# A change to a kernel

A Trainium2 kernel in raw Bass. Each change is traced through the code before it is run; then its result is given, and at the end why.

## The inputs

From the reference program:

~~~python
D_MODEL = 1024
BATCH = 1
SEQ = 2048
DEPTH = 1
HEAD_DIM = 64
D_DIFF = D_MODEL // 2
D_DIL = D_MODEL - D_DIFF
DIFF_V_DIM = 2 * HEAD_DIM
N_HEADS_DIFF = D_DIFF // DIFF_V_DIM
N_HEADS_DIL = D_DIL // HEAD_DIM
D_MIX = D_DIFF + D_DIL
D_IN = 3 * D_DIFF + 3 * D_DIL
DIL_PATTERNS = ((128, 1), (512, 4), (2048, 16))
DIL_BLOCK = 64
Q_BLOCK = 128
D_FF = 4 * D_MODEL
D_PLE = 256
ROPE_THETA = 10000.0
NORM_EPS = 1e-6
SUBLN_EPS = 1e-5
NEG_INF = -1e30
kernel_name = "hybrid_diffattn_dilated_encoder_layer"
_drawn_inputs = setup_inputs
def setup_inputs(seed: int = 0) -> dict:
    key = jax.random.key(seed)
    ks = jax.random.split(key, 20)
    f32 = jnp.float32
    nrm = lambda k, shape, s: jax.random.normal(k, shape, f32) * s
    gain = lambda k, shape: 1.0 + 0.05 * jax.random.normal(k, shape, f32)
    return {
        "x": jax.random.normal(ks[0], (BATCH, SEQ, D_MODEL), f32),
        "p": jax.random.normal(ks[1], (DEPTH, BATCH, SEQ, D_PLE), f32),
        "w_in": nrm(ks[2], (DEPTH, D_MODEL, D_IN), D_MODEL ** -0.5),
        "w_out": nrm(ks[3], (DEPTH, D_MIX, D_MODEL), D_MIX ** -0.5),
        "g_mix": gain(ks[4], (DEPTH, D_MODEL)),
        "lambda_q1": nrm(ks[5], (DEPTH, HEAD_DIM), 0.1),
        "lambda_k1": nrm(ks[6], (DEPTH, HEAD_DIM), 0.1),
        "lambda_q2": nrm(ks[7], (DEPTH, HEAD_DIM), 0.1),
        "lambda_k2": nrm(ks[8], (DEPTH, HEAD_DIM), 0.1),
        "g_subln": gain(ks[9], (DEPTH, DIFF_V_DIM)),
        "g_mlp": gain(ks[10], (DEPTH, D_MODEL)),
        "w_up": nrm(ks[11], (DEPTH, D_MODEL, D_FF), D_MODEL ** -0.5),
        "w_down": nrm(ks[12], (DEPTH, D_FF, D_MODEL), 0.5 * D_FF ** -0.5),
        "g_ple": gain(ks[13], (DEPTH, D_MODEL)),
        "w_ple_gate": nrm(ks[14], (DEPTH, D_MODEL, D_MODEL), D_MODEL ** -0.5),
        "w_ple_proj": nrm(ks[15], (DEPTH, D_PLE, D_MODEL), D_PLE ** -0.5),
        "g_final": gain(ks[16], (D_MODEL,)),
    }
def setup_inputs(seed=0):
    import zlib
    import numpy as np
    out = dict(_drawn_inputs(seed))
    spreads = {}
    factors = {'lambda_q1': 8.0, 'lambda_k2': 3.149, 'g_ple': 7.338}
    for name, (base, spread) in spreads.items():
        noise = np.random.default_rng([zlib.crc32(name.encode()), seed]).standard_normal(out[name].shape)
        drawn = base * np.exp(spread * noise) if base else spread * noise
        out[name] = __import__('jax').numpy.asarray(drawn.astype(out[name].dtype))
    for name, factor in factors.items():
        out[name] = (out[name] * factor).astype(out[name].dtype)
    return out
~~~

## The kernel

This version passes the check below. Parts that the changes do not touch are left out, as marked.

~~~python
from collections import namedtuple
from contextlib import ExitStack
import numpy as np
import concourse.bass as bass
from concourse import mybir
P = 128
SEQ = 2048
DM = 1024
TILES = SEQ // P
PAIRS = TILES // 2
KC = DM // P
HD = 64
GROUP = 512
MAPS = GROUP // HD
D_FF = 4 * DM
D_PLE = 256
NORM_EPS = 1e-6
SUBLN_EPS = 1e-5
SCALE = HD ** -0.5
NEG = -1e30
PATTERNS = ((128, 1), (512, 4), (2048, 16))
RADIUS = 64
LAM_INIT = 0.8 - 0.6 * 1.0
START = 24
ALU = mybir.AluOpType
ACT = mybir.ActivationFunctionType
F32 = mybir.dt.float32
F32R = mybir.dt.float32r
AX = mybir.AxisListType
class Kit:
    def __init__(self, nc, dram):
        self.nc, self.dram, self.sems = nc, dram, []
    def sem(self, name):
        self.sems.append(self.nc.alloc_semaphore(name=name))
        return self.sems[-1]
    def sem_pair(self, name):
        return [self.sem(f"{name}{i}") for i in range(2)]
# ... lines 38 to 46 left out
KB = 1024
FIXED = 3584
# ... lines 49 to 73 left out
    def before(self):
        return Tile(self.q, self.j, 0) if self.s else Tile(self.q - 1, self.j - 1, 1)
# ... lines 76 to 81 left out
def project_phase(kit, block, fixed):
    nc, D = kit.nc, kit.dram
    PW = 2 * P
    V_PAIRS = ((0, 0), (0, 1), (1, 0))
    LAST_V = (1, 1)
    QK_PAIRS = tuple((kind, pair, g) for kind in range(2) for pair in range(2) for g in range(2))
    NV, NQ = len(V_PAIRS), len(QK_PAIRS)
    LAST = NV + NQ
    V_UNITS = NV * TILES
    BLOCKS = SEQ // GROUP
    QK_UNITS = NQ * BLOCKS
    QK_END = V_UNITS + 2 * QK_UNITS
    X_SLOTS, BANKS = 5, 4
    with ExitStack() as mem:
        ps = lambda name, shape: mem.enter_context(nc.psum_tensor("a_" + name, shape, F32))
# ... lines 97 to 116 left out
        def x(t):
            return x_homes[t % X_SLOTS]
# ... lines 119 to 127 left out
        acc_done = kit.sem("a_acc")
        v_done = kit.sem("a_v")
        prod_done, rope_done, rope_hi, rope_lo = (kit.sem("a_" + s) for s in ("prod", "rope", "rope_hi", "rope_lo"))
        def is_v(n):
            return n < NV or n == LAST
        def v_pair(n):
            return V_PAIRS[n] if n < NV else LAST_V
        def v_count(n, t):
            return (n if n < NV else NV) * TILES + t
        def unit(n, t):
            return n * TILES + t if n < NV else QK_END + t
# ... lines 139 to 146 left out
        def by_chunk(w, n):
            return w[n % 2].rearrange("p (c x) -> p c x", c=KC)
        def by_half(w, n):
            return w[n % 2].rearrange("p (h c x) -> p h c x", h=2, c=KC)
# ... lines 151 to 156 left out
        def factor(i):
            return (SCALE, 1.0)[QK_PAIRS[i // BLOCKS][2]]
        def done_by(n):
            return (n + 1) * TILES if n < NV else V_UNITS + (n + 1 - NV) * BLOCKS * 2
# ... lines 161 to 166 left out
        if True:
# ... lines 168 to 336 left out
            def _(pool):
                def root(t):
                    v = slice(t % X_SLOTS, t % X_SLOTS + 1)
                    pool.wait_ge(ssq_done, t + 1)
                    nc.gpsimd.tensor_scalar(mean[:, v], ssq[:, v], 1.0 / DM, NORM_EPS,
                                            ALU.mult, ALU.add).then_inc(mean_done, 1)
                    pool.wait_ge(mean_done, t + 1)
                    if t >= X_SLOTS:
                        pool.wait_ge(xn_done, t - X_SLOTS + 1)
                    nc.gpsimd.tensor_tensor(rstd[:, v], mean[:, v], half[:], ALU.pow).then_inc(rstd_done, 1)
                def split_w(n):
                    for k in range(2):
                        pool.wait_ge(w_hi_done, 2 * n + k + 1)
                        lo_view, raw = split_views(w_lo, n, k)
                        nc.gpsimd.tensor_tensor(lo_view, raw, split_views(w_hi, n, k)[0].bitcast(F32),
                                                ALU.subtract).then_inc(w_lo_done, 1)
                def rope(i):
                    for ab in range(2):
                        pool.wait_ge(prod_done, 4 * i + 2 * ab + 2)
                        nc.gpsimd.tensor_tensor(prod[:, 2 * ab], prod[:, 2 * ab], prod[:, 2 * ab + 1],
                                                (ALU.subtract, ALU.add)[ab]).then_inc(rope_done, 1)
                nc.gpsimd.memset(half[:], -0.5).then_inc(half_set, 1)
                pool.wait_ge(half_set, 1)
                root(0)
                root(1)
                split_w(0)
                root(2)
                split_w(1)
                for t in range(3, TILES):
                    root(t)
                for n in range(2, NV + 1):
                    split_w(n)
                for n in range(NV, NV + NQ):
                    for b in range(BLOCKS):
                        rope((n - NV) * BLOCKS + b)
                        if b == 1:
                            split_w(n + 1)
            @block.tensor
            def _(pe):
                def turn(t):
                    pe.wait_ge(xn_done, t + 1)
                    for b in range(2):
                        if t:
                            pe.wait_ge(lo_done, 2 * t - 1 + b)
                        for c in range(4):
                            ins = nc.tensor.transpose(turned[:, b, c * P:(c + 1) * P],
                                                      x(t)[:, (4 * b + c) * P:(4 * b + c + 1) * P], ident[:])
                        ins.then_inc(turned_done, 1)
                def bank_free(u):
                    b = u - BANKS
                    if 0 <= b < V_UNITS:
                        pe.wait_ge(v_done, b + 1)
                    elif V_UNITS <= b < QK_END:
                        pe.wait_ge(prod_done, 4 * ((b - V_UNITS) // 2) + 3 + (b - V_UNITS) % 2)
                    elif b >= QK_END:
                        pe.wait_ge(v_done, V_UNITS + b - QK_END + 1)
                def values(n, t):
                    u = unit(n, t)
                    pe.wait_ge(w_lo_done, 2 * n + 2)
                    if n == 0:
                        pe.wait_ge(lo_done, 2 * t + 2)
                    bank_free(u)
                    toks = slice(t * P, (t + 1) * P)
                    for c in range(KC):
                        ins = matmul3(nc, acc[:, u % BANKS, :PW], xt_hi[:, c, toks], xt_lo[:, c, toks],
                                      by_chunk(w_hi, n)[:, c], by_chunk(w_lo, n)[:, c], c == 0, c == KC - 1)
                    ins.then_inc(acc_done, 1)
                def project(n, b):
                    pe.wait_ge(w_lo_done, 2 * n + 2)
                    cols = slice(b * GROUP, (b + 1) * GROUP)
                    for ab in range(2):
                        u = V_UNITS + ((n - NV) * BLOCKS + b) * 2 + ab
                        bank_free(u)
                        for c in range(KC):
                            ins = matmul3(nc, acc[:, u % BANKS], by_half(w_hi, n)[:, ab, c], by_half(w_lo, n)[:, ab, c],
                                          xt_hi[:, c, cols], xt_lo[:, c, cols], c == 0, c == KC - 1)
                        ins.then_inc(acc_done, 1)
                pe.wait_ge(const_in, 32)
                turn(0)
                for n in range(NV):
                    for t in range(TILES):
                        if n == 0 and t + 1 < TILES:
                            turn(t + 1)
                        values(n, t)
                for n in range(NV, LAST):
                    for b in range(BLOCKS):
                        project(n, b)
                for t in range(TILES):
                    values(LAST, t)
        def store_last(sp, t):
            store_v(sp, LAST, t)
        def wait_qk_stored(sp):
            for k in range(4):
                sp.wait_ge(stored[k], 16 * (V_UNITS // 4 + QK_UNITS))
        def wait_all_stored(sp):
            for k in range(4):
                sp.wait_ge(stored[k], 16 * (V_UNITS // 4 + QK_UNITS + TILES // 4))
        def wait_qk_buffers(sp):
            sp.wait_ge(acc_done, QK_END)
            sp.wait_ge(prod_done, 4 * QK_UNITS)
            sp.wait_ge(rope_lo, 2 * QK_UNITS)
            sp.wait_ge(w_lo_done, 2 * (LAST + 1))
        def wait_products(eng):
            eng.wait_ge(acc_done, QK_END + TILES)
        def wait_banks(pe):
            pe.wait_ge(v_done, V_UNITS + TILES)
        def wait_constants(dve):
            dve.wait_ge(lam_done, 1)
            dve.wait_ge(gain_done, 1)
    return Projected(store_last, wait_qk_stored, wait_all_stored, wait_qk_buffers, wait_products, wait_banks,
                     wait_constants)
Differed = namedtuple("Differed", "sync_rest pool_rest wait_head2 wait_values wait_results wait_stored")
def differential_phase(kit, block, fixed, project):
    nc, D = kit.nc, kit.dram
    HEADS, VD, KT = MAPS // 2, 2 * HD, SEQ // P
    HALF = SEQ // 2
    STEPS = HEADS * TILES
    UNITS = tuple((m, f) for m in range(2) for f in range(2))
    QT = 4 * P
    RING = 3
    SPLIT = 50
    with ExitStack() as mem:
        ps = lambda name, shape: mem.enter_context(nc.psum_tensor("c_" + name, shape, F32))
        sb = Places(nc, "c_", FIXED)
        kt_hi, kt_lo, v = [None, None], [None, None], [None, None]
        kt_hi[0], kt_lo[0] = sb("kt_hi0", [P, 2, SEQ], F32R), sb("kt_lo0", [P, 2, SEQ], F32R)
        v[0] = sb("v0", [P, KT, VD])
        qs = sb("qs", [P, 2, 2, QT], F32R)
        kt_hi[1], kt_lo[1] = sb("kt_hi1", [P, 2, SEQ], F32R), sb("kt_lo1", [P, 2, SEQ], F32R)
        v[1] = sb("v1", [P, KT, VD])
        e = sb("e", [P, 2, 2, SEQ])
        a_row = sb("a_row", [P, 2, SEQ])
        at = sb("at", [P, 2, KT, P])
        neg_half = sb("neg_half", [P, 2, 2])
        neg_max = sb("neg_max", [P, 2, 2])
        sums = sb("sums", [P, 2, 2, 2])
        den = sb("den", [P, 4, 2])
        rec = sb("rec", [P, 1])
        coef = sb("coef", [P, 1])
        o = sb("o", [P, 2, VD])
        o_junk = sb("o_junk", [P, VD])
        ssq = sb("ssq", [P, 2])
        eps = sb("eps", [P, 1])
        mean = sb("mean", [P, 1])
        rstd = sb("rstd", [P, 2])
        out = sb("out", [P, 2, VD])
        assert sb.next <= FIXED + 158 * KB
        ident, half, gain, neg_lam = fixed.ident, fixed.half, fixed.gain, fixed.neg_lam
        turned = ps("turned", [P, 512])
        pv = ps("pv", [P, 512])
        scores = ps("scores", [P, 2 * RING, 512])
        k_in, q_in, stored, v_in = (kit.sem_pair("c_" + s) for s in ("k_in", "q_in", "stored", "v_in"))
        names = "scored halved negmax exp den rec coef a a_turned at pv o ssq eps mean rstd out"
        S = {name: kit.sem("c_" + name) for name in names.split()}
        def bank(n, u):
            b = (4 * n + u + 1) % RING
            return scores[:, 2 * b:2 * b + 2].rearrange("p b k -> p (b k)")
        def rows(g, h, ab, u):
            return D["qkt"][0, g, h // 2, ab, u, h % 2 * HD:h % 2 * HD + HD].rearrange("(m d) s -> d m s", d=32)
        def load_q(sp, m):
            if m >= 2:
                sp.wait_ge(S["scored"], 4 * 4 * (m - 1))
            for k in range(4):
                sp.dma_start(qs[32 * k:32 * k + 32, m % 2].bitcast(F32),
                             rows(0, m // 4, k % 2, k // 2)[:, :, m % 4 * QT:m % 4 * QT + QT]
                             ).then_inc(q_in[m % 2], 16)
        def load_k(sp, h):
            if h >= 2:
                sp.wait_ge(S["scored"], 4 * TILES * (h - 1))
            for u, kt in enumerate((kt_hi, kt_lo)):
                for k in range(4):
                    sp.dma_start(kt[h % 2][32 * k:32 * k + 32].bitcast(F32),
                                 rows(1, h, k % 2, u)).then_inc(k_in[h % 2], 16)
        def load_v(sp, h):
            if h >= 2:
                sp.wait_ge(S["pv"], 4 * TILES * (h - 1))
            sp.dma_start(v[h % 2][:], D["vd"][:, h * VD:(h + 1) * VD].rearrange("(t p) d -> p t d", p=P)
                         ).then_inc(v_in[h % 2], 16)
        def store(sp, n):
            h, t = n // TILES, n % TILES
            sp.wait_ge(S["out"], n + 1)
            sp.dma_start(D["od"][t * P:(t + 1) * P, h * VD:(h + 1) * VD], out[:, n % 2]).then_inc(stored[n % 2], 16)
        def sync_steps(sp, steps):
            for n in steps:
                if n % 4 == 2 and n // 4 + 2 < STEPS // 4:
                    load_q(sp, n // 4 + 2)
                if n >= 3:
                    store(sp, n - 3)
                if n % TILES == 4 and n >= TILES and n // TILES + 1 < HEADS:
                    load_k(sp, n // TILES + 1)
                    load_v(sp, n // TILES + 1)
        def root(pool, n):
            s, first = n % 2, den[:, n % 4, 0:1]
            pool.wait_ge(S["den"], n + 1)
            pool.wait_ge(S["mean"], n)
            nc.gpsimd.tensor_scalar(eps[:], first, first, SUBLN_EPS, ALU.mult, ALU.mult).then_inc(S["eps"], 1)
            pool.wait_ge(S["eps"], n + 1)
            pool.wait_ge(S["ssq"], n + 1)
            pool.wait_ge(S["rstd"], n)
            nc.gpsimd.tensor_scalar(mean[:], ssq[:, s:s + 1], 1.0 / VD, eps[:],
                                    ALU.mult, ALU.add).then_inc(S["mean"], 1)
            pool.wait_ge(S["mean"], n + 1)
            if n >= 2:
                pool.wait_ge(S["out"], n - 1)
            nc.gpsimd.tensor_tensor(rstd[:, s:s + 1], mean[:], half[:], ALU.pow).then_inc(S["rstd"], 1)
        if True:
            @block.sync
            def _(sp):
                project.wait_qk_buffers(sp)
                project.wait_qk_stored(sp)
                load_q(sp, 0)
                load_k(sp, 0)
                load_v(sp, 0)
                load_q(sp, 1)
                for t in range(TILES):
                    project.store_last(sp, t)
                project.wait_all_stored(sp)
                project.wait_products(sp)
                load_k(sp, 1)
                load_v(sp, 1)
                sync_steps(sp, range(SPLIT))
            @block.scalar
            def _(act):
                def exp(n, u):
                    m, f = UNITS[u]
                    act.wait_ge(S["negmax"], 2 * n + m + 1)
                    if n >= 2:
                        act.wait_ge(S["a"], 2 * (n - 2) + f + 1)
                    nc.scalar.activation(e[:, n % 2, m, f * HALF:(f + 1) * HALF], bank(n, u),
                                         ACT.Exp, bias=neg_max[:, n % 2, m:m + 1],
                                         accum_out=sums[:, n % 2, m, f:f + 1]).then_inc(S["exp"], 1)
                def a_copy(n, g):
                    act.wait_ge(S["a_turned"], n * 4 + g + 1)
                    if n >= 2:
                        act.wait_ge(S["pv"], 4 * (n - 2) + g + 1)
                    nc.scalar.copy(at[:, n % 2, 4 * g:4 * g + 4].rearrange("p c t -> p (c t)"), turned[:]).then_inc(S["at"], 1)
                def o_copy(n):
                    act.wait_ge(S["pv"], 4 * n + 4)
                    if n >= 2:
                        act.wait_ge(S["out"], n - 1)
                    nc.scalar.copy(o[:, n % 2], pv[:, :VD]).then_inc(S["o"], 1)
                def square(n):
                    act.wait_ge(S["o"], n + 1)
                    act.wait_ge(S["ssq"], n)
                    if n >= 2:
                        act.wait_ge(S["mean"], n - 1)
                    nc.scalar.activation(o_junk[:], o[:, n % 2], ACT.Square,
                                         accum_out=ssq[:, n % 2:n % 2 + 1]).then_inc(S["ssq"], 1)
                for n in range(-2, STEPS + 2):
                    for q in range(4):
                        k, u = (n + 1, q + 2) if q < 2 else (n + 2, q - 2)
                        if q == 0 and n >= 2:
                            o_copy(n - 2)
                        if 0 <= k < STEPS:
                            exp(k, u)
                        if 0 <= n < STEPS:
                            a_copy(n, q)
                        if q == 1 and n >= 2:
                            square(n - 2)
            @block.vector
            def _(dve):
                def maximum(n, u):
                    m, f = UNITS[u]
                    dve.wait_ge(S["scored"], 4 * n + u + 1)
                    if n:
                        dve.wait_ge(S["negmax"], 2 * n + m - 1)
                    nc.vector.tensor_reduce(neg_half[:, m, f:f + 1], bank(n, u),
                                            AX.X, ALU.max, negate=True).then_inc(S["halved"], 1)
                def whole(n, m):
                    dve.wait_ge(S["halved"], 4 * n + 2 * m + 2)
                    if n >= 2:
                        dve.wait_ge(S["exp"], 4 * (n - 2) + 2 * m + 2)
                    nc.vector.tensor_tensor(neg_max[:, n % 2, m:m + 1], neg_half[:, m, 0:1], neg_half[:, m, 1:2],
                                            ALU.min).then_inc(S["negmax"], 1)
                def denominators(n):
                    dve.wait_ge(S["exp"], 4 * n + 4)
                    if n >= 4:
                        dve.wait_ge(S["eps"], n - 3)
                    nc.vector.tensor_tensor(den[:, n % 4], sums[:, n % 2, :, 0], sums[:, n % 2, :, 1],
                                            ALU.add).then_inc(S["den"], 1)
                def reciprocal(n):
                    dve.wait_ge(S["den"], n + 1)
                    dve.wait_ge(S["coef"], n)
                    nc.vector.reciprocal(rec[:], den[:, n % 4, 1:2]).then_inc(S["rec"], 1)
                def coefficient(n):
                    dve.wait_ge(S["rec"], n + 1)
                    dve.wait_ge(S["a"], 2 * n)
                    nc.vector.tensor_scalar(coef[:], den[:, n % 4, 0:1], neg_lam[:], rec[:],
                                            ALU.mult, ALU.mult).then_inc(S["coef"], 1)
                def combine(n, f):
                    s, cols = n % 2, slice(f * HALF, (f + 1) * HALF)
                    dve.wait_ge(S["coef"], n + 1)
                    if n >= 2:
                        dve.wait_ge(S["a_turned"], 4 * (n - 2) + 2 * f + 2)
                    nc.vector.scalar_tensor_tensor(out=a_row[:, s, cols], in0=e[:, s, 1, cols], scalar=coef[:],
                                                   in1=e[:, s, 0, cols], op0=ALU.mult, op1=ALU.add).then_inc(S["a"], 1)
                def result(n):
                    s = n % 2
                    dve.wait_ge(S["rstd"], n + 1)
                    if n >= 2:
                        dve.wait_ge(stored[s], n // 2 * 16)
                    nc.vector.scalar_tensor_tensor(out=out[:, s], in0=o[:, s], scalar=rstd[:, s:s + 1],
                                                   in1=gain[:], op0=ALU.mult, op1=ALU.mult).then_inc(S["out"], 1)
                project.wait_constants(dve)
                for n in range(-2, STEPS + 2):
                    for q in range(4):
                        if n + 2 < STEPS:
                            maximum(n + 2, q)
                        if q == 0 and 0 <= n < STEPS:
                            combine(n, 1)
                        if q % 2 == 1 and n + 2 < STEPS:
                            whole(n + 2, q // 2)
                        if q == 2 and n >= 2:
                            result(n - 2)
                        if q == 2 and 0 <= n + 1 < STEPS:
                            denominators(n + 1)
                            reciprocal(n + 1)
                            coefficient(n + 1)
                        if q == 3 and 0 <= n + 1 < STEPS:
                            combine(n + 1, 0)
            @block.gpsimd
            def _(pool):
                for n in range(SPLIT):
                    root(pool, n)
            @block.tensor
            def _(pe):
                def score(n, u):
                    m, f = UNITS[u]
                    h, t, U = n // TILES, n % TILES, 4 * n + u
                    if u == 0:
                        pe.wait_ge(q_in[n // 4 % 2], 64 * (n // 8 + 1))
                    if t == 0 and u == 0:
                        pe.wait_ge(k_in[h % 2], 128 * (h // 2 + 1))
                    if U == 2:
                        project.wait_banks(pe)
                    if U >= RING:
                        pe.wait_ge(S["exp"], U - RING + 1)
                    queries = qs[:, n // 4 % 2, m, t % 4 * P:t % 4 * P + P]
                    for b in range(2):
                        cols = slice(f * HALF + b * 512, f * HALF + b * 512 + 512)
                        found = scores[:, (U + 1) % RING * 2 + b]
                        nc.tensor.matmul(found, queries, kt_hi[h % 2][:, m, cols], start=True, stop=False)
                        ins = nc.tensor.matmul(found, queries, kt_lo[h % 2][:, m, cols], start=False, stop=True)
                    ins.then_inc(S["scored"], 1)
                def turn(n, g):
                    pe.wait_ge(S["a"], 2 * n + g // 2 + 1)
                    pe.wait_ge(S["at"], 4 * n + g)
                    for c in range(4):
                        ins = nc.tensor.transpose(turned[:, c * P:(c + 1) * P],
                                                  a_row[:, n % 2, (4 * g + c) * P:(4 * g + c + 1) * P], ident[:])
                    ins.then_inc(S["a_turned"], 1)
                def values(n, g):
                    h, s = n // TILES, n % 2
                    if g == 0:
                        pe.wait_ge(S["o"], n)
                        pe.wait_ge(v_in[h % 2], 16 * (h // 2 + 1))
                    pe.wait_ge(S["at"], 4 * n + g + 1)
                    for c in range(4 * g, 4 * g + 4):
                        ins = nc.tensor.matmul(pv[:, :VD], at[:, s, c], v[h % 2][:, c], start=(c == 0), stop=(c == KT - 1))
                    ins.then_inc(S["pv"], 1)
                for n in range(-2, STEPS + 1):
                    for q in range(4):
                        if n + 2 < STEPS:
                            score(n + 2, q)
                        if 0 <= n < STEPS:
                            turn(n, q)
                        if 0 <= n - 1 < STEPS:
                            values(n - 1, q)
        def sync_rest(sp):
            sync_steps(sp, range(SPLIT, STEPS + 3))
        def pool_rest(pool):
            for n in range(SPLIT, STEPS):
                root(pool, n)
        def wait_head2(eng):
            eng.wait_ge(S["scored"], 4 * TILES * (HEADS - 1))
            eng.wait_ge(S["pv"], 4 * TILES * (HEADS - 1))
        def wait_values(eng):
            eng.wait_ge(S["pv"], 4 * STEPS)
        def wait_results(eng):
            eng.wait_ge(S["o"], STEPS)
        def wait_stored(sp):
            for s in range(2):
                sp.wait_ge(stored[s], 16 * STEPS // 2)
    return Differed(sync_rest, pool_rest, wait_head2, wait_values, wait_results, wait_stored)
def dilated_phase(kit, block, fixed, differ):
    nc, D = kit.nc, kit.dram
    HEADS, NP = MAPS, len(PATTERNS)
    WORK = NP * PAIRS
    EDGE = RADIUS
    VW = 2 * HD + 2
    W1 = HD + 1
    KEYS = P + 2 * RADIUS
    SUB = [TILES // d for _, d in PATTERNS]
    CHUNKS = [n + 1 if n > 1 else 1 for n in SUB]
    BASE = [0, CHUNKS[0], CHUNKS[0] + CHUNKS[1] * PATTERNS[1][1]]
    N_CHUNKS = BASE[2] + CHUNKS[2] * PATTERNS[2][1]
    V_LOADS = [16 * (d + 2 if n > 1 else 1) for (_, d), n in zip(PATTERNS, SUB)]
    STORES = [16 * (d if n > 1 else 1) for (_, d), n in zip(PATTERNS, SUB)]
    with ExitStack() as mem:
        ps = lambda name, shape: mem.enter_context(nc.psum_tensor("b_" + name, shape, F32))
        early = Places(nc, "b_", FIXED)
        v = early("v", [P, N_CHUNKS, VW])
        q4 = early("q4", [P, 4, SEQ // 4], F32R)
        masks = early("masks", [P, 4, KEYS])
        assert early.next <= FIXED + 40 * KB
        late = Places(nc, "b_", FIXED + 40 * KB)
        beyond = Places(nc, "b_", FIXED + 158 * KB)
        kt, qs = [None, None], [None, None]
        for s, sb in enumerate((beyond, late)):
            kt[s] = sb(f"kt{s}", [P, 2, SEQ + 2 * EDGE], F32R)
            qs[s] = sb(f"qs{s}", [P, SEQ], F32R)
        k4 = beyond("k4", [P, 2, 4, SEQ // 4 + 2 * EDGE], F32R)
        k16 = late("k16", [P, 2, 16, SEQ // 16], F32R)
        q16 = late("q16", [P, 16, SEQ // 16], F32R)
        masked = late("masked", [P, 4, 2, KEYS])
        e = late("e", [P, 4, 2, KEYS])
        et = late("et", [P, 2, 4, P])
        nout = late("nout", [P, NP, TILES, W1])
        md_all = late("md_all", [P, NP, TILES, HEADS, 2])
        assert late.next <= FIXED + 152 * KB
        ident = fixed.ident
        pv = ps("pv", [P, 2, 4 * P])
        scores = ps("scores", [P, 4, 2, KEYS])
        turned = ps("turned", [P, 2, 4, P])
        const_in, zeroed = kit.sem("b_const_in"), kit.sem("b_zeroed")
        k_in, q_in = kit.sem_pair("b_k_in"), kit.sem_pair("b_q_in")
        v_in, stored = ([kit.sem(f"b_{s}{p}") for p in range(NP)] for s in ("v_in", "stored"))
        md_stored = kit.sem("b_md_stored")
        names = "scored masked exp e_turn et pv out spread4 spread16 md"
        S = {name: kit.sem("b_" + name) for name in names.split()}
        MASK, EXP, TURN, VALUES, OUT = 1, 2, 3, 4, 5
        LAST = OUT
        TOTAL = HEADS * WORK
        def head(w):
            return w // WORK
        def pattern(w):
            return w % WORK // PAIRS
        def tile_of(w, s):
            t = w % PAIRS * 2 + s
            return t // SUB[pattern(w)], t % SUB[pattern(w)]
        def used(w, t):
            return t if pattern(w) < 2 else t[:, :, :P]
        if True:
            @block.sync
            def _(sp):
                def load_qk(h):
                    rows = lambda g, ab, u: D["qkt"][1, g, h // 4, ab, u, h % 4 * 32:h % 4 * 32 + 32]
                    if h >= 2:
                        sp.wait_ge(S["scored"], (h - 2) * WORK + PAIRS)
                        sp.wait_ge(S["spread4"], 3 * (h - 1))
                        sp.wait_ge(S["spread16"], 3 * (h - 1))
                    for k in range(4):
                        sp.dma_start(qs[h % 2][32 * k:32 * k + 32].bitcast(F32), rows(0, k % 2, k // 2)
                                     ).then_inc(q_in[h % 2], 16)
                    for u in range(2):
                        for k in range(4):
                            sp.dma_start(kt[h % 2][32 * k:32 * k + 32, u, EDGE:EDGE + SEQ].bitcast(F32),
                                         rows(1, k % 2, u)).then_inc(k_in[h % 2], 16)
                def load_v(h, p):
                    d, n, b = PATTERNS[p][1], SUB[p], BASE[p]
                    src = D["vg"][:, h * HD:(h + 2) * HD].rearrange("(k r) x -> r k x", r=d)
                    dst = v[:, b:b + CHUNKS[p] * d, 1:1 + 2 * HD].rearrange("p (r c) x -> p r c x", r=d)
                    if n == 1:
                        sp.dma_start(dst[:, :, 0], src.rearrange("r k x -> k r x")).then_inc(v_in[p], 16)
                        return
                    for r in range(d):
                        sp.dma_start(dst[:, r, 1:n], src[r, RADIUS:RADIUS + (n - 1) * P].rearrange(
                            "(c p) x -> p c x", p=P)).then_inc(v_in[p], 16)
                    sp.dma_start(dst[RADIUS:, :, 0], src[:, :RADIUS].rearrange("r k x -> k r x")).then_inc(v_in[p], 16)
                    sp.dma_start(dst[:RADIUS, :, n], src[:, n * P - RADIUS:].rearrange(
                        "r k x -> k r x")).then_inc(v_in[p], 16)
                def by_token(t, p):
                    d, n = PATTERNS[p][1], SUB[p]
                    if n == 1:
                        return [t.rearrange("(k r) x -> k r x", r=d)]
                    return [t.rearrange("(c p r) x -> r p c x", p=P, r=d)[r] for r in range(d)]
                def store(h, p):
                    sp.wait_ge(S["out"], h * WORK + (p + 1) * PAIRS)
                    views = by_token(D["nd"][p].rearrange("s h d -> s (h d)")[:, bass.ts(h, HD)], p)
                    for r, view in enumerate(views):
                        n = TILES // len(views)
                        first = 1 - h % 2
                        sp.dma_start(view, nout[:, p, r * n:(r + 1) * n, first:first + HD]).then_inc(stored[p], 16)
                load_qk(0)
                differ.wait_head2(sp)
                sp.dma_start(masks[:], D["masks"][:]).then_inc(const_in, 16)
                for p in range(NP):
                    load_v(0, p)
                differ.sync_rest(sp)
                differ.wait_values(sp)
                load_qk(1)
                for h in range(HEADS):
                    for p in range(NP):
                        store(h, p)
                        if h % 2 and h + 1 < HEADS:
                            sp.wait_ge(S["pv"], h * WORK + (p + 1) * PAIRS)
                            load_v(h + 1, p)
                        if p == 0 and h + 2 < HEADS:
                            load_qk(h + 2)
                sp.wait_ge(S["md"], NP * HEADS)
                for p in range(NP):
                    views = by_token(D["md"][p].rearrange("s h c -> s (h c)"), p)
                    for r, view in enumerate(views):
                        n = TILES // len(views)
                        sp.dma_start(view, md_all[:, p, r * n:(r + 1) * n].rearrange("p t h c -> p t (h c)")
                                     ).then_inc(md_stored, 16)
                differ.wait_stored(sp)
                for p in range(NP):
                    sp.wait_ge(stored[p], STORES[p] * HEADS)
                sp.wait_ge(md_stored, sum(STORES))
            @block.scalar
            def _(act):
                def exp(w):
                    act.wait_ge(S["masked"], 2 * w + 2)
                    if w >= 4:
                        act.wait_ge(S["e_turn"], w - 3)
                    h, p = head(w), pattern(w)
                    for s in range(2):
                        t = w % PAIRS * 2 + s
                        nc.scalar.activation(used(w, e[:, w % 4])[:, s], used(w, masked[:, w % 4])[:, s], ACT.Exp,
                                             bias=md_all[:, p, t, h, 0:1], scale=-1.0).then_inc(S["exp"], 1)
                def e_copy(w):
                    act.wait_ge(S["e_turn"], w + 1)
                    if w >= 2:
                        act.wait_ge(S["pv"], w - 1)
                    c = 4 if pattern(w) < 2 else 2
                    nc.scalar.copy(et[:, w % 2, :c], turned[:, w % 2, :c]).then_inc(S["et"], 1)
                for w in range(TOTAL + LAST):
                    if EXP <= w < TOTAL + EXP:
                        exp(w - EXP)
                    if TURN <= w < TOTAL + TURN:
                        e_copy(w - TURN)
            @block.vector
            def _(dve):
                def mask(w):
                    dve.wait_ge(S["scored"], w + 1)
                    if w >= 4:
                        dve.wait_ge(S["exp"], 2 * w - 6)
                    h, p = head(w), pattern(w)
                    for s in range(2):
                        j, t = tile_of(w, s)[1], w % PAIRS * 2 + s
                        if SUB[p] == 1:
                            allowed, found = masks[:, 3, RADIUS:RADIUS + P], scores[:, w % 4, s, s * P:s * P + P]
                        else:
                            allowed = masks[:, 0 if j == 0 else 2 if j == SUB[p] - 1 else 1]
                            found = scores[:, w % 4, s]
                        nc.vector.tensor_tensor_reduce(used(w, masked[:, w % 4])[:, s], found, allowed, -1.0, 3e38,
                                                       ALU.add, ALU.min, md_all[:, p, t, h, 0:1]).then_inc(S["masked"], 1)
                def output(w):
                    h, p = head(w), pattern(w)
                    dve.wait_ge(S["pv"], w + 1)
                    if w % PAIRS == 0 and h:
                        dve.wait_ge(stored[p], h * STORES[p])
                        dve.wait_ge(S["md"], NP * (h - 1) + p + 1)
                    t = w % PAIRS * 2
                    nc.vector.tensor_copy(nout[:, p, t:t + 2],
                                          pv[:, w % 2, :2 * W1].rearrange("p (s x) -> p s x", s=2)).then_inc(S["out"], 1)
                dve.wait_ge(const_in, 16)
                for w in range(TOTAL + LAST):
                    if MASK <= w < TOTAL + MASK:
                        mask(w - MASK)
                    if OUT <= w < TOTAL + OUT:
                        output(w - OUT)
# ... lines 900 to 917 left out
                def sums(h, p):
                    pool.wait_ge(S["out"], h * WORK + (p + 1) * PAIRS)
                    nc.gpsimd.tensor_copy(md_all[:, p, :, h, 1], nout[:, p, :, h % 2 * HD]).then_inc(S["md"], 1)
# ... lines 921 to 1019 left out
def mix_phase(kit):
    nc, D = kit.nc, kit.dram
    G, NP, H = 2, len(PATTERNS), MAPS
    with ExitStack() as mem:
        sb = lambda name, shape, dt=F32: mem.enter_context(nc.sbuf_tensor("d_" + name, shape, dt))
        ps = lambda name, shape: mem.enter_context(nc.psum_tensor("d_" + name, shape, F32))
# ... lines 1026 to 1059 left out
        S = {name: kit.sem("d_" + name) for name in names.split()}
        with nc.Block() as block:
# ... lines 1062 to 1223 left out
            def _(pool):
                def merge(a):
                    pool.wait_ge(S["parts"], a.n + (1 + START))
                    nc.gpsimd.tensor_tensor(two[:], parts[:, 0], parts[:, 1], ALU.add).then_inc(S["two"], 1)
                    pool.wait_ge(S["two"], a.n + (1 + START))
                    pool.wait_ge(S["m_turn"], a.n * 2 - 2 + START)
                    nc.gpsimd.tensor_tensor(mixed[:, a.s, GROUP:], two[:], parts[:, 2], ALU.add).then_inc(S["merged"], 1)
                def root(a):
                    v = slice(a.s, a.s + 1)
                    pool.wait_ge(S["mean"], a.n + (1 + START))
                    nc.gpsimd.tensor_tensor(rstd[:, v], mean[:, v], half[:], ALU.pow).then_inc(S["rstd"], 1)
                for name in "two merged rstd".split():
                    pool.sem_inc(S[name], START)
                nc.gpsimd.memset(half[:], -0.5).then_inc(half_set, 1)
                pool.wait_ge(half_set, 1)
                merge(Tile(0, 0, 0))
                merge(Tile(0, 0, 1))
                def step(a, first, more):
                    if more == 2:
                        merge(a.next(2))
                    root(a)
                lagged_pass(pool, step, lambda a: None)
            @block.tensor
            def _(pe):
                def turn(a, bank, src, before, done, gate):
                    gate(a)
                    for b in range(2):
                        pe.wait_ge(S[before], a.n * 2 + (b - 1 + START))
                        for c in range(4):
                            ins = nc.tensor.transpose(bank[:, b, c * P:(c + 1) * P],
                                                      src[:, a.s, (4 * b + c) * P:(4 * b + c + 1) * P], ident[:])
                        ins.then_inc(S[done], 1)
                def mixed_ready(a):
                    pe.wait_ge(S["merged"], a.n + (1 + START))
                    pe.wait_ge(od_in[a.s], a.j * 16 + 16)
                def hn_ready(a):
                    pe.wait_ge(S["hn"], a.n + (1 + START))
                def project(a):
                    pe.wait_ge(S["m_lo"], a.n * 2 + (2 + START))
                    for g in range(G):
                        pe.wait_ge(S["w_lo"], g + 1 + START)
                        pe.wait_ge(S["h"], a.n * 2 + (g - 3 + START))
                        for c in range(KC):
                            ins = matmul3(nc, acc[:, a.s, g], mt_hi[:, a.s, c], mt_lo[:, a.s, c],
                                          w_hi[:, g, c], w_lo[:, g, c], c == 0, c == KC - 1)
                        ins.then_inc(S["acc"], 1)
                for name in "m_turn acc h_turn".split():
                    pe.sem_inc(S[name], START)
                pe.wait_ge(const_in, 32)
                turn(Tile(0, 0, 0), m_turned, mixed, "m_lo", "m_turn", mixed_ready)
                def turn_h(a):
                    turn(a, h_turned, hn, "h_out", "h_turn", hn_ready)
                def step(a, first, more):
                    if more:
                        turn(a.next(1), m_turned, mixed, "m_lo", "m_turn", mixed_ready)
                    project(a)
                    if not first:
                        turn_h(a.before())
                lagged_pass(pe, step, turn_h)
def mlp_phase(kit):
    nc, D = kit.nc, kit.dram
    FB, FT, TB = D_FF // 256, 2, 2
    HALVES, HT = 2, TILES // 2
    H_SLOTS = HT + 5
    with ExitStack() as mem:
        sb = lambda name, shape, dt=F32: mem.enter_context(nc.sbuf_tensor("e_" + name, shape, dt))
        ps = lambda name, shape: mem.enter_context(nc.psum_tensor("e_" + name, shape, F32))
# ... lines 1291 to 1307 left out
        S = {name: kit.sem("e_" + name) for name in names.split()}
        UNITS = [(f, t) for t in range(TB) for f in range(FT)]
        DU = HT * 2
        def slot(z, t):
            return (z * HT + t) % H_SLOTS
# ... lines 1313 to 1368 left out
            def _(act):
                def split_xt(z, tiles):
                    for t in tiles:
                        act.wait_ge(xt_in[t], z * 16 + 16)
                        nc.scalar.copy(xt_hi[:, :, t * P:(t + 1) * P],
                                       xt_lo[:, :, t * P:(t + 1) * P].bitcast(F32)).then_inc(S["xt_hi"], 1)
                def split_up(n):
                    act.wait_ge(up_in, n * 16 + 16)
                    act.wait_ge(S["up_acc"], n * 4 + START)
                    nc.scalar.copy(up_hi[:], up_raw[:]).then_inc(S["up_hi"], 1)
                def step(z, f, n, following):
                    act.wait_ge(down_in, n * 16 + 16)
                    act.wait_ge(S["down_acc"], n * DU + START)
                    nc.scalar.copy(down_hi[:], down_raw[:]).then_inc(S["down_hi"], 1)
                    if isinstance(f, int) and f == 0:
                        split_xt(z, range(HT // TB, HT))
                    for k, (ft, tb) in enumerate(UNITS):
                        act.wait_ge(S["up_acc"], n * 4 + (k + 1 + START))
                        act.wait_ge(S["sq"], n * 4 + (k - 1 + START))
                        nc.scalar.activation(r[:, k % 2], up_acc[:, k % 2], ACT.Relu).then_inc(S["relu"], 1)
                        act.wait_ge(S["sq"], n * 4 + (k + 1 + START))
                        nc.scalar.copy(u_hi[:, ft, tb * 512:(tb + 1) * 512], sq[:, k % 2]).then_inc(S["u_hi"], 1)
                    if following is not None or z + 1 < HALVES:
                        split_up(n + 1)
                    if following is None and z + 1 < HALVES:
                        split_xt(z + 1, range(HT // TB))
                for name in "xt_hi up_hi down_hi relu u_hi".split():
                    act.sem_inc(S[name], START)
                split_xt(0, range(1))
                split_up(0)
                split_xt(0, range(1, HT // TB))
                blocks(act, step)
            @block.vector
            def _(dve):
                def split_xt(z, tiles):
                    for t in tiles:
                        dve.wait_ge(S["xt_hi"], z * HT + t + 1 + START)
                        tile = xt_lo[:, :, t * P:(t + 1) * P]
                        nc.vector.tensor_tensor(tile, tile.bitcast(F32), xt_hi[:, :, t * P:(t + 1) * P].bitcast(F32),
                                                ALU.subtract).then_inc(S["xt_lo"], 1)
                def split_up(n):
                    dve.wait_ge(S["up_hi"], n + (1 + START))
                    nc.vector.tensor_tensor(up_lo[:], up_raw[:], up_hi[:].bitcast(F32),
                                            ALU.subtract).then_inc(S["up_lo"], 1)
                def step(z, f, n, following):
                    dve.wait_ge(S["down_hi"], n + (1 + START))
                    nc.vector.tensor_tensor(down_lo[:], down_raw[:], down_hi[:].bitcast(F32),
                                            ALU.subtract).then_inc(S["down_lo"], 1)
                    first = isinstance(f, int) and f == 0
                    if first:
                        split_xt(z, range(HT // TB, HT))
                    for k in range(DU):
                        t, g = k // 2, k % 2
                        dve.wait_ge(S["down_acc"], n * DU + (k + 1 + START))
                        if first and g == 0:
                            dve.wait_ge(h_in[z * HT + t], 16)
                        if k == 0:
                            dve.wait_ge(S["h"], n * DU + START)
                        cols = slice(g * 512, (g + 1) * 512)
                        nc.vector.tensor_tensor(h[:, slot(z, t), cols], down_acc[:, k % 4], h[:, slot(z, t), cols],
                                                ALU.add).then_inc(S["h"], 1)
                        if k == 2 and (following is not None or z + 1 < HALVES):
                            split_up(n + 1)
                        if following is None and z + 1 < HALVES and k % 3 == 1 and k >= 4:
                            split_xt(z + 1, [(k - 4) // 3])
                for name in "xt_lo up_lo down_lo h".split():
                    dve.sem_inc(S[name], START)
                split_xt(0, range(1))
                split_up(0)
                split_xt(0, range(1, HT // TB))
                blocks(dve, step)
            @block.gpsimd
            def _(pool):
                def step(z, f, n, following):
                    for k, (ft, tb) in enumerate(UNITS):
                        pool.wait_ge(S["relu"], n * 4 + (k + 1 + START))
                        pool.wait_ge(S["u_lo"], n * 4 + (k - 1 + START))
                        nc.gpsimd.tensor_tensor(sq[:, k % 2], r[:, k % 2], r[:, k % 2], ALU.mult).then_inc(S["sq"], 1)
                        pool.wait_ge(S["u_hi"], n * 4 + (k + 1 + START))
                        cols = slice(tb * 512, (tb + 1) * 512)
                        nc.gpsimd.tensor_tensor(u_lo[:, ft, cols], sq[:, k % 2], u_hi[:, ft, cols].bitcast(F32),
                                                ALU.subtract).then_inc(S["u_lo"], 1)
                for name in "sq u_lo".split():
                    pool.sem_inc(S[name], START)
                blocks(pool, step)
            @block.tensor
            def _(pe):
                def step(z, f, n, following):
                    pe.wait_ge(S["up_lo"], n + (1 + START))
                    for k, (ft, tb) in enumerate(UNITS):
                        if isinstance(f, int) and f == 0:
                            if ft == 0:
                                pe.wait_ge(S["xt_lo"], z * HT + (tb + 1) * (HT // TB) + START)
                        pe.wait_ge(S["relu"], n * 4 + (k - 1 + START))
                        cols = slice(tb * 512, (tb + 1) * 512)
                        for c in range(KC):
                            ins = matmul3(nc, up_acc[:, k % 2], up_hi[:, c, ft * P:(ft + 1) * P],
                                          up_lo[:, c, ft * P:(ft + 1) * P], xt_hi[:, c, cols], xt_lo[:, c, cols],
                                          c == 0, c == KC - 1)
                        ins.then_inc(S["up_acc"], 1)
                    pe.wait_ge(S["down_lo"], n + (1 + START))
                    for k in range(DU):
                        t, g = k // 2, k % 2
                        if k % (DU // TB) == 0:
                            pe.wait_ge(S["u_lo"], n * 4 + ((k // (DU // TB) + 1) * FT + START))
                        pe.wait_ge(S["h"], n * DU + (k - 3 + START))
                        toks, cols = slice(t * P, (t + 1) * P), slice(g * 512, (g + 1) * 512)
                        for c in range(FT):
                            ins = matmul3(nc, down_acc[:, k % 4], u_hi[:, c, toks], u_lo[:, c, toks],
                                          down_hi[:, c, cols], down_lo[:, c, cols], c == 0, c == FT - 1)
                        ins.then_inc(S["down_acc"], 1)
                for name in "up_acc down_acc".split():
                    pe.sem_inc(S[name], START)
                blocks(pe, step)
def gate_phase(kit):
    nc, D = kit.nc, kit.dram
    G, PC = 2, D_PLE // P
    with ExitStack() as mem:
        sb = lambda name, shape, dt=F32: mem.enter_context(nc.sbuf_tensor("f_" + name, shape, dt))
        ps = lambda name, shape: mem.enter_context(nc.psum_tensor("f_" + name, shape, F32))
# ... lines 1489 to 1514 left out
        S = {name: kit.sem("f_" + name) for name in names.split()}
        with nc.Block() as block:
            @block.sync
            def _(sp):
                def load(a):
                    sp.wait_ge(S["hn"], a.n - 1 + START)
                    sp.dma_start(h[:, a.s], D["h2"][bass.ts(a.t, P)]).then_inc(h_in[a.s], 16)
                    sp.wait_ge(S["e_turn"], a.n - 1 + START)
                    sp.dma_start(emb[:, a.s], D["p"][bass.ts(a.t, P)]).then_inc(emb_in[a.s], 16)
                def load_again(a):
                    sp.wait_ge(S["h3"], a.n * 2 - 2 + START)
                    sp.dma_start(res[:, a.s], D["h2"][bass.ts(a.t, P)]).then_inc(res_in[a.s], 16)
                def store(a):
                    sp.wait_ge(S["out"], a.n + (1 + START))
                    sp.dma_start(D["out"][bass.ts(a.t, P)], out[:, a.s]).then_inc(stored[a.s], 16)
                for s in range(2):
                    sp.sem_inc(stored[s], 16)
                load(Tile(0, 0, 0))
                sp.dma_start(ident[:], D["ident"][:]).then_inc(const_in, 16)
                sp.dma_start(gain[:], D["g_ple"].partition_broadcast(P)).then_inc(const_in, 16)
                sp.dma_start(gain_final[:], D["g_final"].partition_broadcast(P)).then_inc(const_in, 16)
                for g in range(G):
                    sp.wait_ge(S["w_lo"], g + START)
                    sp.dma_start(w_raw[:], D["w_ple_gate"][:, g * GROUP:(g + 1) * GROUP].rearrange(
                        "(c p) n -> p c n", p=P)).then_inc(w_in, 16)
                    if g == 0:
                        sp.dma_start(e_raw[:], D["w_ple_proj"].rearrange("(c p) n -> p c n", p=P)).then_inc(e_in, 16)
                        load(Tile(0, 0, 1))
                        load_again(Tile(0, 0, 0))
                def pair(j, last):
                    for s in range(2):
                        a = Tile(j, j, s)
                        if not last:
                            load(a.next(2))
                        if not (last and s == 1):
                            load_again(a.next(1))
                        store(a)
                one_pass(sp, pair)
                for s in range(2):
                    sp.wait_ge(stored[s], 16 * (PAIRS + 1))
# ... lines 1555 to 1662 left out
            def _(pool):
                def root(a):
                    v = slice(a.s, a.s + 1)
                    pool.wait_ge(S["mean"], a.n + (1 + START))
                    nc.gpsimd.tensor_tensor(rstd[:, v], mean[:, v], half[:], ALU.pow).then_inc(S["rstd"], 1)
                def add(a):
                    pool.wait_ge(res_in[a.s], a.j * 16 + 16)
                    for g in range(G):
                        pool.wait_ge(S["gated"], a.n * 2 + (g + 1 + START))
                        if g == 0:
                            pool.wait_ge(S["out"], a.n - 1 + START)
                        cols = slice(g * GROUP, (g + 1) * GROUP)
                        nc.gpsimd.tensor_tensor(h3[:, a.s, cols], res[:, a.s, cols], gated[:, g],
                                                ALU.add).then_inc(S["h3"], 1)
                def root2(a):
                    v = slice(a.s, a.s + 1)
                    pool.wait_ge(S["mean2"], a.n + (1 + START))
                    nc.gpsimd.tensor_tensor(rstd2[:, v], mean2[:, v], half[:], ALU.pow).then_inc(S["rstd2"], 1)
                for name in "rstd h3 rstd2".split():
                    pool.sem_inc(S[name], START)
                nc.gpsimd.memset(half[:], -0.5).then_inc(half_set, 1)
                pool.wait_ge(half_set, 1)
                root(Tile(0, 0, 0))
                root(Tile(0, 0, 1))
                def pair(j, last):
                    for s in range(2):
                        a = Tile(j, j, s)
                        if not last:
                            root(a.next(2))
                        add(a)
                        root2(a)
                one_pass(pool, pair)
# ... lines 1695 to 1738 left out
PHASES = (mix_phase, mlp_phase, gate_phase)
# ... lines 1740 to 1755 left out
def shape_constants():
# ... lines 1757 to 1759 left out
    rot = np.stack([np.tile(cos.T, (4, 1)), np.tile(sin.T, (4, 1))], 1)
# ... lines 1761 to 1766 left out
INPUTS = {
# ... lines 1768 to 1772 left out
def kernel(**inputs):
# ... lines 1774 to 1781 left out
    for name, a in arrays.items():
        dram[name[:-5]] = nc.dram_tensor(name, a.shape, F32, kind="ExternalInput").ap()
    dram["out"] = nc.dram_tensor("out_dram", (SEQ, DM), F32, kind="ExternalOutput").ap()
# ... lines 1785 to 1794 left out
    ]:
        dram[name] = nc.dram_tensor("s_" + name, shape, dt).ap()
# ... lines 1797 to 1800 left out
~~~

## The check

Each version is built for the chip and then run in the instruction-level simulator with its race detector on. The run must end, and the outputs must be finite and agree with the reference within bounds. A version can fail by a data race, a semaphore race, a deadlock, NaN or inf, wrong values, a read of memory that it has not written, or a refusal by the build. The simulator fills memory that was never written with NaN and refuses most reads of bytes that still belong to an earlier tile.

## Change 1, to the kernel above

~~~diff
--- before.py
+++ after.py
@@ -542,7 +542,7 @@
         if True:
             @block.sync
             def _(sp):
-                project.wait_qk_buffers(sp)
+                pass
                 project.wait_qk_stored(sp)
                 load_q(sp, 0)
                 load_k(sp, 0)
@@ -668,7 +668,7 @@
                     if t == 0 and u == 0:
                         pe.wait_ge(k_in[h % 2], 128 * (h // 2 + 1))
                     if U == 2:
-                        project.wait_banks(pe)
+                        pass
                     if U >= RING:
                         pe.wait_ge(S["exp"], U - RING + 1)
                     queries = qs[:, n // 4 % 2, m, t % 4 * P:t % 4 * P + P]
~~~

### Trace

1. The hunks.
 - Sync block of `differential_phase`: `project.wait_qk_buffers(sp)` becomes `pass`. It held four waits, on `acc_done`, `prod_done`, `rope_lo` and `w_lo_done`, ahead of the first DMA writes into `qs`, `kt_hi[0]`, `kt_lo[0]`, `v[0]`.
 - `score` on the tensor queue: at `U == 2`, `project.wait_banks(pe)` becomes `pass`. It held `pe.wait_ge(v_done, V_UNITS + TILES)` ahead of the first write into one pair of banks of `scores`.

2. Constants for hunk 1. `NV` = 3, `NQ` = 8, `LAST` = 11, `V_UNITS` = 48, `BLOCKS` = 4, `QK_UNITS` = 32, `QK_END` = 48 + 64 = 112. The removed waits were `acc_done` ≥ 112, `prod_done` ≥ 128, `rope_lo` ≥ 64, `w_lo_done` ≥ 24. What remains is `wait_qk_stored`: each `stored[k]` ≥ 16 × (12 + 32) = 704.

3. Does 704 on all four semaphores imply the removed counts? It counts completed DMAs, and stored rotated q/k data must come after its products and its high/low split. The lines of those stores are left out, so the exact waits inside them are not settled here. By dataflow, `acc_done`, `prod_done` and `rope_lo` are plausibly covered.

4. `w_lo_done` ≥ 24 belongs to `split_w(11)`, which feeds values of `LAST`, not q/k. Pool issues it at `n` = 10, `b` = 1, then `rope(42 - 12)` = `rope(30)` and `rope(31)`. `rope(31)` is in the stored chain. The Trainium skill's GPSIMD page says each core starts instruction N+1 after finishing its share of N, so full completion of a later rope covers the earlier split on all cores. The chain thus carries `split_w(11)` on Pool, and through `w_hi_done` its producer. Hunk 1 therefore has a path of order that seems sound, short of the unseen store lines and buffer addresses. No fault is established from it.

5. Hunk 2, the banks. `differential_phase` allocates `turned` (one bank), `pv` (one bank), then `scores` of `2 * RING` = 6 banks: all eight banks of PSUM. So every bank of the projection's `acc` (four banks, `BANKS` = 4) lies under some tensor of this phase. `found = scores[:, (U + 1) % RING * 2 + b]`: U = 0 takes pair 1, U = 1 takes pair 2, U = 2 takes pair 0. If allocation ascends from bank 0, these are banks 4-5, 6-7 and 2-3.

6. Where is `acc`? Its `ps` line is left out. If it comes first it holds banks 0-3, and pair 0 is `acc` slots 2 and 3; U = 0 and U = 1 then miss it. That fits the original code, which guards precisely U = 2. If `acc` sat at banks 2-5 behind `turned`, slots 0 and 1 would be pair 0, while U = 0 would write slots 2 and 3 with no guard even before the change; the passing version's clean run excludes that layout. Bank 0 and 1 users here (`turned`, `pv`) are reached only after `S["a"]` and `S["at"]`, so later.

7. Who still reads slots 2 and 3? `values(LAST, t)` uses u = 112 + t, slot t % 4. Tiles 14 and 15 (u = 126, 127) land in slots 2 and 3. Their evacuation ends in `v_done`, whose last values are 63 and 64.

8. Which waits on the tensor queue reach those counts now? The last `bank_free(127)` has b = 123, so `v_done` ≥ 48 + 123 - 112 + 1 = 60: tiles 0 to 11 only. Then n = -2 runs `score(0, 0)`, `score(0, 1)`, `score(0, 2)`. `score(0, 0)` waits `q_in[0]` ≥ 64 and `k_in[0]` ≥ 128. U = 2 has no `S["exp"]` wait, because 2 < `RING`.

9. Could `q_in` or `k_in` carry v_done ≥ 64? On sync, `load_q(sp, 0)` and `load_k(sp, 0)` are issued after `wait_qk_stored` and before the loop over `project.store_last(sp, t)` and `wait_all_stored`. So those semaphores can fill while the last value tiles are still being computed. No route is left from the reads of tiles 14 and 15 to the U = 2 matmul.

10. Does queue order help? `values(LAST, 15)` precedes the scores on the same queue, so its writes land first. The evacuating reader is another engine, and TensorE cannot read PSUM. The first U = 2 matmul has `start=True` and overwrites slot 2, the next pair slot 3, with all partitions shared. After tile 15 only eight matmuls (U = 0 and 1) separate them. That is a delay, not an order. The Trainium skill's PSUM page says that a matmul write against another engine's read in one bank and quadrant is a collision, which the hardware does not arbitrate.

11. Remaining places. For U ≥ 3 the `S["exp"]` wait orders each pair behind its reader. U = 3 returns to pair 1 with `exp` ≥ 1. No count goes unmet, since both hunks only remove waits; a hang is excluded. Values could be spoiled only through the same unordered overwrite.

12. Weighing. Hunk 1 looks largely covered by the store counts. Hunk 2 leaves the U = 2 score write unordered against the reads of `acc` tiles 14 and 15, on every schedule, with the bank layout inferred from the guard and the eight-bank total. The forecast is a data race on PSUM.

Verdict before the run: it fails with a data race (chance of passing: 5 in 100).

### Result

The version failed with a data race.

~~~text
PsumBankConflict: PSUM bank conflict (core 0): PE WRITE(c_scores) and the earlier DVE READ(a_acc) both use PSUM bank 2, partitions 0-31, and nothing orders them: the earlier instruction is DVE instruction #308 and engine PE is only synchronized with DVE instructions through #305.
Prior Instruction I-1687 : DVE TensorCopy wait:S[a_stored2]>=752 out=[dt.float32@a_hl_66_set+1024:[[2048, 128], [1, 256]]] in=[dt.float32@a_acc_set+1024:[[2048, 128], [1, 256]]]  update:S[a_v]++1
Current Instruction I-10467 :  PE Matmult out=[dt.float32@c_scores_set:[[3072, 128], [1, 512]]] in=[dt.float32r@c_kt_hi0_5431_set+2048:[[4096, 128], [1, 512]], dt.float32r@c_qs_5434_set+512:[[2048, 128], [1, 128]]] start_tensor_calc=True stop_tensor_calc=False tile_size=(128, 128) tile_position=(0, 0) 
~~~

## Trying a fix

Step 9 found it: DVE #308 reads `a_acc_set+1024`, slot 2 (tile 14 by step 7), while PE, synchronized only through DVE #305, writes `c_scores` in bank 2. `project.wait_banks(pe)` at `U == 2` supplies the missing order; that `pass` is the fault.

~~~diff
--- before.py
+++ after.py
@@ -669,5 +669,5 @@
                         pe.wait_ge(k_in[h % 2], 128 * (h // 2 + 1))
                     if U == 2:
-                        pass
+                        project.wait_banks(pe)
                     if U >= RING:
                         pe.wait_ge(S["exp"], U - RING + 1)
~~~

`v_done` at 64 orders both tile 14 and tile 15 reads before the first write to pair 0. The wait passed in the original kernel and adds no cycle. `wait_qk_buffers` stays removed: the first query and key loads had filled `q_in[0]` and `k_in[0]` before this matmul without a report. A remaining risk is a later buffer overwrite, such as `v[0]`, whose protection rests on left-out store waits. Chance of passing: 88 in 100.

The patched version passed the check.

The run confirms that the restored wait removes the reported conflict. It leaves the chip unsettled, as the patched version was not run on one. The patch cures the fault: the copies of tiles 14 and 15 now precede the `U == 2` write. It gives up the change's second hunk and that overlap. The first hunk, now alone, passes the check, so the `v[0]` risk in the forecast brought no report.

## Why change 1 failed

Two engines must not touch one PSUM bank and quadrant unordered. By the Trainium skill's PSUM page, the hardware does not arbitrate; colliding reads mostly return wrong data with error 1004, and a write that lands first destroys tile 14's sums. Before the change, `project.wait_banks(pe)` required `v_done` ≥ 48 + 16 = 64. The copy also sits behind a DMA store, so a chip is exposed; not run.

The trace in hindsight. Steps 8 and 9 decided it, and both hold: PE's own waits fall four copies short, and no load semaphore carries the rest.

Step 6 inferred the place of `acc` from the guard, since its line is left out; the message confirms it by putting slot 2 in bank 2. Steps 3 and 4 rested on unseen store lines. The patched version still lacks `wait_qk_buffers` and passes, so the checker finds the order that remains sufficient there; the chip is not settled by that.

To carry over. When a wait before the first write of a reused PSUM bank is removed, find the last accesses to that bank by another engine and compare their count with the highest count that the writing engine's remaining waits imply, directly or through other semaphores.
